# A change to a kernel

A Trainium2 kernel in Tile. Each change is traced through the code before it is run; then its result is given, and at the end why.

## The inputs

From the reference program:

~~~python
D_MODEL = 1024
BATCH = 1
SEQ = 512
DEPTH = 2
N_A = DEPTH // 2
N_B = DEPTH - N_A
Q_BLOCK = 128
RMS_EPS = 1e-6
FOX_HEADS = 16
FOX_HEAD_DIM = D_MODEL // FOX_HEADS
FOX_WIDTH = FOX_HEADS * FOX_HEAD_DIM
MLA_HEADS = 16
MLA_NOPE = 64
MLA_ROPE = 32
MLA_V = 64
KV_RANK = 4 * MLA_V
Q_RANK = 12 * MLA_V
ROPE_THETA = 10000.0
D_FF = ((8 * D_MODEL // 3 + 255) // 256) * 256
kernel_name = "yoco_fox_mla_hybrid"
_drawn_inputs = setup_inputs
def setup_inputs(seed: int = 0) -> dict:
    key = jax.random.key(seed)
    ks = jax.random.split(key, 24)
    def nrm(k, shape, fan_in):
        return jax.random.normal(k, shape, jnp.float32) * (fan_in ** -0.5)
    def gain(k, shape):
        return 1.0 + 0.02 * jax.random.normal(k, shape, jnp.float32)
    x = jax.random.normal(ks[0], (BATCH, SEQ, D_MODEL), jnp.float32)
    positions = jnp.broadcast_to(jnp.arange(SEQ, dtype=jnp.int32), (BATCH, SEQ))
    return {
        "x": x,
        "positions": positions,
        "attn_norm": gain(ks[1], (DEPTH, D_MODEL)),
        "ffn_norm": gain(ks[2], (DEPTH, D_MODEL)),
        "w_gate": nrm(ks[3], (DEPTH, D_MODEL, D_FF), D_MODEL),
        "w_up": nrm(ks[4], (DEPTH, D_MODEL, D_FF), D_MODEL),
        "w_down": nrm(ks[5], (DEPTH, D_FF, D_MODEL), D_FF),
        "fox_w_in": nrm(ks[6], (N_A, D_MODEL, 3 * FOX_WIDTH + FOX_HEADS), D_MODEL),
        "fox_b_f": 3.0 + 0.5 * jax.random.normal(ks[7], (N_A, FOX_HEADS), jnp.float32),
        "fox_w_o": nrm(ks[8], (N_A, FOX_WIDTH, D_MODEL), FOX_WIDTH),
        "kv_norm": gain(ks[9], (D_MODEL,)),
        "w_kv_a": nrm(ks[10], (D_MODEL, KV_RANK + MLA_ROPE), D_MODEL),
        "ckv_norm": gain(ks[11], (KV_RANK,)),
        "w_uk": nrm(ks[12], (KV_RANK, MLA_HEADS, MLA_NOPE), KV_RANK),
        "w_uv": nrm(ks[13], (KV_RANK, MLA_HEADS, MLA_V), KV_RANK),
        "mla_w_dq": nrm(ks[14], (N_B, D_MODEL, Q_RANK), D_MODEL),
        "cq_norm": gain(ks[15], (N_B, Q_RANK)),
        "mla_w_uq": nrm(ks[16], (N_B, Q_RANK, MLA_HEADS * (MLA_NOPE + MLA_ROPE)), Q_RANK),
        "mla_w_o": nrm(ks[17], (N_B, MLA_HEADS * MLA_V, D_MODEL), MLA_HEADS * MLA_V),
        "final_norm": gain(ks[18], (D_MODEL,)),
    }
def setup_inputs(seed=0):
    import zlib
    import numpy as np
    out = dict(_drawn_inputs(seed))
    spreads = {}
    factors = {'attn_norm': 4.637,
     'ffn_norm': 2.735,
     'kv_norm': 8.0,
     'ckv_norm': 8.0,
     'cq_norm': 8.0,
     'final_norm': 2.908}
    for name, (base, spread) in spreads.items():
        noise = np.random.default_rng([zlib.crc32(name.encode()), seed]).standard_normal(out[name].shape)
        drawn = base * np.exp(spread * noise) if base else spread * noise
        out[name] = __import__('jax').numpy.asarray(drawn.astype(out[name].dtype))
    for name, factor in factors.items():
        out[name] = (out[name] * factor).astype(out[name].dtype)
    return out
~~~

## The kernel

This version passes the check below. Parts that the changes do not touch are left out, as marked.

~~~python
import math
from contextlib import ExitStack
import concourse.bass as bass
import concourse.tile as tile
from concourse import mybir
from concourse.masks import make_identity
from concourse._compat import with_exitstack
F32 = mybir.dt.float32
F32R = mybir.dt.float32r
BF16 = mybir.dt.bfloat16
I32 = mybir.dt.int32
AF = mybir.ActivationFunctionType
ALU = mybir.AluOpType
AX = mybir.AxisListType
P = 128
S = 512
NB = S // P
D = 1024
KT = D // P
FF = 2816
FT = FF // P
H = 16
NPAIR = H // 2
HD = 64
FOXW = H * HD
NOPE = 64
ROPE = 32
QW = NOPE + ROPE
KVR = 256
QR = 768
QT = QR // P
EPS = 1e-6
BIG = 1e30
CH = 1152
RND = 1.5 * 2.0 ** 23
TWO_PI = 2.0 * math.pi
def _two_pi_parts():
    import numpy as np
    parts, rest = [], TWO_PI
    for _ in range(3):
        m, e = math.frexp(rest)
        p = math.floor(math.ldexp(m, 12)) * math.ldexp(1.0, e - 12)
        parts.append(float(np.float32(p)))
        rest -= p
    parts.append(float(np.float32(rest)))
    return parts
# ... lines 47 to 54 left out
):
    nc = tc.nc
    PE, ACT, DVE, POOL, SP = nc.tensor, nc.scalar, nc.vector, nc.gpsimd, nc.sync
    const = ctx.enter_context(tc.tile_pool(name="const", bufs=1))
    wp = ctx.enter_context(tc.tile_pool(name="wp", bufs=3))
    big = ctx.enter_context(tc.tile_pool(name="big", bufs=2))
    tmp = ctx.enter_context(tc.tile_pool(name="tmp", bufs=4))
    small = ctx.enter_context(tc.tile_pool(name="small", bufs=8))
    PS = bass.MemoryType.PSUM
    ps_mm = ctx.enter_context(tc.tile_pool(name="ps_mm", bufs=2, space=PS))
    ps_s = ctx.enter_context(tc.tile_pool(name="ps_s", bufs=3, space=PS))
    ps_t = ctx.enter_context(tc.tile_pool(name="ps_t", bufs=2, space=PS))
    ps_o = ctx.enter_context(tc.tile_pool(name="ps_o", bufs=1, space=PS))
    def bank(pool, name):
        return pool.tile([P, 512], F32, name=name, tag="bank")
    dense_i = [0]
    def dense_bank():
        dense_i[0] += 1
        return bank(ps_mm if dense_i[0] % 5 < 2 else ps_s, "dn")
    def tmp_tile(name):
        return tmp.tile([P, 512], F32, name=name, tag="tmp")
    def kslice(w, c0, c1, k0=0, k1=None):
        v = w.rearrange("(k p) c -> p k c", p=P)
        return v[:, k0:(v.shape[1] if k1 is None else k1), c0:c1]
    def plain(n, shared=False):
        def f(stage, hi, lo):
            for a in range(0, n, 512):
                b = min(a + 512, n)
                ACT.copy(out=hi[:, a:b], in_=stage[:, a:b])
                (POOL if shared and a else DVE).tensor_tensor(
                    out=lo[:, a:b], in0=stage[:, a:b], in1=hi.bitcast(F32)[:, a:b], op=ALU.subtract)
        return f
    def gained(nk, nc_, gcol):
        def f(stage, hi, lo):
            for k in range(nk):
                sl = slice(k * nc_, (k + 1) * nc_)
                ACT.activation(out=hi[:, sl], in_=stage[:, sl], func=AF.Copy, scale=gcol(k))
                DVE.scalar_tensor_tensor(out=lo[:, sl], in0=stage[:, sl], scalar=gcol(k),
                                         in1=hi.bitcast(F32)[:, sl], op0=ALU.mult, op1=ALU.subtract)
        return f
    ACT_QUEUE = ("uk", "uq", "uv")
# ... lines 96 to 99 left out
    def spec(key, dmas, split):
        specs.append((key, dmas, split))
    def _dma(i):
        st = wp.tile([P, CH], F32, name="wstage", tag="ws", bufs=2)
# ... lines 104 to 114 left out
    def _split(i):
        hi = wp.tile([P, CH], F32R, name="whi", tag="wh")
        lo = wp.tile([P, CH], F32R, name="wlo", tag="wl")
        specs[i][2](stages.pop(i), hi, lo)
        splits[i] = (hi, lo)
    def advance(i):
        while ctr["dma"] < min(i + 3, len(specs)):
            while ctr["split"] < ctr["dma"] - 1:
                _split(ctr["split"])
                ctr["split"] += 1
            _dma(ctr["dma"])
            ctr["dma"] += 1
        while ctr["split"] < min(i + 2, len(specs)):
            _split(ctr["split"])
            ctr["split"] += 1
    def getw(key):
        i = ctr["get"]
        assert specs[i][0] == key, (specs[i][0], key)
        advance(i)
        ctr["get"] += 1
        return splits.pop(i)
    FOX_PAIRS = [6, 7, 0, 1, 2, 3, 4, 5]
    FOX_QUADS = [3, 0, 1, 2]
    def spec_cols(key, w, c0, n=P, nk=KT, gain=None, shared=False):
        spec(key, [(0, (nk, n), kslice(w, c0, c0 + n))],
             plain(nk * n, shared) if gain is None else gained(nk, n, gain))
    w_in = fox_w_in[0]
    def spec_fox_qk(pp):
        spec_cols(("q", pp), w_in, pp * P, shared=True)
        spec_cols(("k", pp), w_in, FOXW + pp * P, shared=True)
    def spec_fox_v(qd):
        n = 272 if qd == 3 else 256
        for hf in range(2):
            c0 = 2 * FOXW + qd * 256
            spec(("v", qd, hf), [(0, (4, n), kslice(w_in, c0, c0 + n, 4 * hf, 4 * hf + 4))],
                 plain(4 * n, qd != 3))
# ... lines 151 to 161 left out
    def spec_ffn_up(l):
        for m in range(FT):
            spec_cols(("g", l, m), w_gate[l], m * P)
            spec_cols(("u", l, m), w_up[l], m * P)
    DK = [(0, 8), (8, 15), (15, 22)]
    spec_ffn_up(0)
    for m in range(KT):
        for k0, k1 in DK:
            spec(("d", 0, m, k0), [(0, (k1 - k0, P), kslice(w_down[0], m * P, (m + 1) * P, k0, k1))],
                 plain((k1 - k0) * P))
    gain_t = const.tile([P, P], F32, name="gain_t")
    def gcol(base):
        return lambda k: gain_t[:, base + k:base + k + 1]
    G_ATTN, G_FFN, G_KV, G_CKV, G_CQ = 0, 16, 32, 40, 42
    for hf in range(2):
        spec(("kva", hf), [(0, (4, KVR + ROPE), kslice(w_kv_a, 0, KVR + ROPE, 4 * hf, 4 * hf + 4))],
             gained(4, KVR + ROPE, gcol(G_KV + 4 * hf)))
    for m in range(QT):
        spec_cols(("dq", m), mla_w_dq[0], m * P, gain=gcol(G_ATTN + 8))
    uk_f = w_uk.rearrange("r h d -> r (h d)")
    uv_f = w_uv.rearrange("r h d -> r (h d)")
    def spec_uk(pp):
        spec_cols(("uk", pp), uk_f, pp * P, nk=2)
    def spec_uv(qd):
        spec_cols(("uv", qd), uv_f, qd * 256, n=256, nk=2)
    def spec_uq(qd):
        for hf_ in range(2):
            spec(("uq", qd, hf_), [(0, (3, 4 * QW), kslice(mla_w_uq[0], qd * 4 * QW, (qd + 1) * 4 * QW,
                                                          3 * hf_, 3 * hf_ + 3))], plain(3 * 4 * QW))
    spec_uk(0)
    spec_uq(0)
    spec_uv(0)
    for i in range(NPAIR):
        qd = i // 2
        if i % 2 == 0:
            spec_uk(i + 1)
            if qd < 3:
                spec_uq(qd + 1)
        elif qd < 3:
            spec_uk(i + 1)
            spec_uv(qd + 1)
    for m in range(KT):
        spec_cols(("mwo", m), mla_w_o[0], m * P)
    spec_ffn_up(1)
    for hf in range(2):
        for k in range(0, FT, 2):
            spec(("d1", hf, k), [(0, (2, 512), kslice(w_down[1], hf * 512, hf * 512 + 512, k, k + 2))], plain(1024))
    ident = const.tile([P, P], F32, name="ident")
# ... lines 210 to 212 left out
    def load_gains(base, src):
        ACT.dma_start(out=grow[base:base + src.shape[0], 0:P], in_=src)
    warm = tmp.tile([P, S], BF16, name="warm", tag="tmp")
    DVE.memset(warm, 0.0)
    idle = small.tile([P, 1], F32, name="idle", tag="idle", bufs=1)
    POOL.memset(idle, 0.0)
    def preload(func, after):
        ACT.activation(out=idle, in_=after, func=func, scale=0.0)
    preload(AF.Exp, idle)
    def gain_columns(lo, hi):
        pg = bank(ps_o, "pg")
        if lo == G_ATTN:
            for _ in range(9):
                PE.matmul(pg, lhsT=warm[:, 0:P], rhs=warm, start=True, stop=True)
        PE.transpose(pg[:, 0:P], grow[:, 0:P], ident)
        DVE.tensor_copy(out=gain_t[:, lo:hi], in_=pg[:, lo:hi])
    SP.dma_start(out=grow[0:16, 0:P], in_=attn_norm.rearrange("l (k p) -> (l k) p", p=P))
    xtok = big.tile([P, NB, D], F32, name="xtok", tag="big")
# ... lines 231 to 239 left out
    mask = const.tile([P, S], F32, name="mask")
# ... lines 241 to 243 left out
    ones = const.tile([P, 1], F32, name="ones")
    POOL.memset(ones, 1.0)
    h_all = const.tile([P, KT, S], F32, name="h_all")
    hT = [h_all[:, k, :] for k in range(KT)]
    class Rms:
        def __init__(self, n, width, eps=EPS):
            self.n, self.width, self.eps, self.i = n, width, eps, 0
            self.acc = tmp_tile("acc")
        def add(self, src):
            if self.i == 0:
                ACT.activation(out=self.acc, in_=src, func=AF.Square)
            else:
                sq = tmp_tile("sq")
                ACT.activation(out=sq, in_=src, func=AF.Square)
                (DVE if self.i == self.n - 1 else POOL).tensor_tensor(out=self.acc, in0=self.acc, in1=sq, op=ALU.add)
            self.i += 1
        def finish(self):
            ss = bank(ps_o, "ss")
            for b in range(NB):
                PE.matmul(ss[:, b:b + 1], lhsT=self.acc[:, b * P:(b + 1) * P], rhs=ones,
                          start=(b == 0), stop=(b == NB - 1))
            return rsqrt_col(ss[:, 0:NB], self.width)
    def rsqrt_col(ssum, width):
        v = small.tile([P, NB], F32, name="ms", tag="ms", bufs=2)
        y = small.tile([P, NB], F32, name="inv_col", tag="icol", bufs=4)
        t = small.tile([P, NB], F32, name="nt", tag="nt", bufs=2)
        DVE.tensor_scalar(out=v, in0=ssum, scalar1=1.0 / width, scalar2=EPS, op0=ALU.mult, op1=ALU.add)
        DVE.tensor_scalar(out=y.bitcast(I32), in0=v.bitcast(I32), scalar1=-0.5, scalar2=float(0x5F3759DF),
                          op0=ALU.mult, op1=ALU.add)
        DVE.tensor_scalar(out=v, in0=v, scalar1=-0.5, scalar2=None, op0=ALU.mult)
        for _ in range(3):
# ... lines 275 to 278 left out
    def to_row(col, scale=1.0):
        yb = tmp_tile("yb").rearrange("p (b c) -> p b c", b=NB)
        DVE.tensor_copy(out=yb, in_=col.rearrange("p (b o) -> p b o", o=1).broadcast_to([P, NB, P]))
        pr = bank(ps_o, "pr")
        for b in range(NB):
            PE.transpose(pr[:, b * P:(b + 1) * P], yb[:, b, :], ident)
        row = const.tile([P, S], F32, name="inv_row", tag="inv_row", bufs=2)
        ACT.activation(out=row, in_=pr, func=AF.Copy, scale=scale)
        return row
    def mm3(o, wh, wl, xh, xl, start, stop):
        PE.matmul(o, lhsT=wh, rhs=xh, start=start, stop=False)
        PE.matmul(o, lhsT=wh, rhs=xl, start=False, stop=False)
        PE.matmul(o, lhsT=wl, rhs=xh, start=False, stop=stop)
    def kview(t, n=P):
        return t[:, :(t.shape[1] // n) * n].rearrange("p (k c) -> p k c", c=n)
    def dense(o, wt, xs, ks, first, last):
        wh, wl = kview(wt[0]), kview(wt[1])
        for i, k in enumerate(ks):
            mm3(o, wh[:, k, :], wl[:, k, :], xs[:, 0, k, :], xs[:, 1, k, :],
                first and i == 0, last and i == len(ks) - 1)
    def gained_split(dst, k, src, g):
        if g is None:
            ACT.copy(out=dst[:, 0, k, :], in_=src)
            DVE.tensor_tensor(out=dst[:, 1, k, :], in0=src, in1=dst.bitcast(F32)[:, 0, k, :], op=ALU.subtract)
        else:
            ACT.activation(out=dst[:, 0, k, :], in_=src, func=AF.Copy, scale=g)
            DVE.scalar_tensor_tensor(out=dst[:, 1, k, :], in0=src, scalar=g, in1=dst.bitcast(F32)[:, 0, k, :],
                                     op0=ALU.mult, op1=ALU.subtract)
    def new_xs(name):
        return big.tile([P, 2, KT, S], F32R, name=name, tag="big")
    PT_A = [(0, 0), (0, 1), (0, 2), (0, 3)]
    PT_B = [(1, 1), (1, 2), (1, 3)]
    PT_C = [(3, 3), (2, 2), (2, 3)]
    PV_BLK = [(0, 4, 0), (1, 8, 1), (2, 2, 2), (3, 0, 2)]
    POFF = [0, 128, 384, 768]
    T_FIRST = ((PT_A, 4), (PT_B, 8))
    T_LAST = ((PT_C, 1),)
    class Attn:
        def __init__(self, pool):
            self.pool = pool
            self.pt = [pool.tile([P, 11 * P], F32R, name=f"pt{i}") for i in range(2)]
            for t in self.pt:
                POOL.memset(t.bitcast(F32)[:, 0:P], 0.0)
        def scores(self, passes):
            sA, sB, sC = (bank(ps_s, "s") for _ in range(3))
            self.views = []
            for qb, (t, off, n) in enumerate(((sA, 0, 256), (sA, 256, 256), (sB, 0, 384), (sC, 0, 512))):
                for i, (a, b) in enumerate(passes):
                    PE.matmul(t[:, off:off + n], lhsT=a[:, qb * P:(qb + 1) * P], rhs=b[:, 0:n],
                              start=(i == 0), stop=(i == len(passes) - 1))
                self.views.append(t[:, off:off + (qb + 1) * P])
        def softmax(self):
            self.p = self.pool.tile([P, 10 * P], F32, name="p", tag="p", bufs=1)
            ssum = small.tile([P, NB], F32, name="ssum", tag="ssum", bufs=2)
            nm = small.tile([P, NB], F32, name="nm", tag="nm", bufs=2)
            rs = small.tile([P, NB], F32, name="rs", tag="rs", bufs=2)
# ... lines 335 to 349 left out
        def transposes(self, which):
            for blks, c0 in which:
                t = bank(ps_o if blks is PT_C else ps_t, "t")
                for i, (kb, qb) in enumerate(blks):
                    PE.transpose(t[:, i * P:(i + 1) * P],
                                 self.p[:, POFF[qb] + kb * P:POFF[qb] + (kb + 1) * P], ident)
                n = len(blks) * P
                sl = slice(c0 * P, c0 * P + n)
                ACT.copy(out=self.pt[0][:, sl], in_=t[:, :n])
                DVE.tensor_tensor(out=self.pt[1][:, sl], in0=t[:, :n], in1=self.pt[0].bitcast(F32)[:, sl],
                                  op=ALU.subtract)
        def values(self, v, oraw, hb):
            o = bank(ps_o, "o")
            mms = [(kb, blk, q0, part) for kb, blk, q0 in PV_BLK for part in range(2)]
            for i, (kb, blk, q0, part) in enumerate(mms):
                n = S - q0 * P
                PE.matmul(o[:, q0 * P:S], lhsT=v(kb), rhs=self.pt[part][:, blk * P:blk * P + n],
                          start=(i == 0), stop=(i == len(mms) - 1))
            ot = tmp_tile("ot")
            ACT.copy(out=ot[0:64], in_=o[64:128])
            DVE.tensor_tensor(out=oraw[hb * 64:hb * 64 + 64], in0=o[0:64], in1=ot[0:64], op=ALU.add)
    def distribute(fills, steps, at):
        share = sum(c for c, _ in steps) / len(at)
        done = 0.0
        for c, f in steps:
            fills.setdefault(at[min(int((done + 0.5 * c) / share), len(at) - 1)], []).append(f)
            done += c
    def attention(att, order, passes, v, oT, fills):
        n_heads = 2 * len(order)
        att.scores(passes(0))
        att.softmax()
        for f in fills.get(-1, []):
            f()
        for n in range(n_heads):
            p, hb = divmod(n, 2)
            more = n + 1 < n_heads
            if more:
                att.scores(passes(n + 1))
            att.transposes(T_FIRST)
            att.transposes(T_LAST)
            if more:
                att.softmax()
            for f in fills.get(n, []):
                f()
            if hb == 0:
                oraw = tmp_tile("oraw")
            att.values(v(n), oraw, hb)
            if hb == 1:
                pp = order[p]
                ACT.copy(out=oT[:, 0, pp, :], in_=oraw)
                (POOL if more else DVE).tensor_tensor(
                    out=oT[:, 1, pp, :], in0=oraw, in1=oT.bitcast(F32)[:, 0, pp, :], op=ALU.subtract)
        for f in fills.get(n_heads, []):
            f()
    def out_step(prefix, opened, oT, order, m, c0, c1):
        def go():
            if m not in opened:
                opened[m] = getw((prefix, m)), bank(ps_mm if m < 2 else ps_s, "wo"), 0
            w, o, done = opened[m]
            dense(o, w, oT, order[c0:c1], done == 0, False)
            opened[m] = w, o, c1
        return go
    def v_unit(key, src, nk, halves, V, new_v, col, extra=None):
        steps = []
        st = {}
        n = 272 if extra else 256
        def go(hf, ks, b):
            if "w" not in st or st["hf"] != hf:
                st["w"] = getw(key(hf))
                st["hf"] = hf
                if not V:
                    V.extend(new_v())
            if hf == 0 and extra:
                st[b] = (dense_bank(), 0)
            elif hf == 0:
                st[b] = (st[b - 1][0] if b % 2 else bank(ps_mm, "vv"), (b % 2) * 256)
            wh = st["w"][0][:, :len(ks) * n].rearrange("p (k c) -> p k c", c=n)
            wl = st["w"][1][:, :len(ks) * n].rearrange("p (k c) -> p k c", c=n)
            t, off = st[b]
            first = hf == 0 and off == 0
            last = hf == halves - 1 and (extra or off == 256)
            for i, k in enumerate(ks):
                xh = src[:, 0, k, b * P:(b + 1) * P]
                xl = src[:, 1, k, b * P:(b + 1) * P]
                f, l = i == 0, i == len(ks) - 1
                PE.matmul(t[:, off:off + n], lhsT=xh, rhs=wh[:, i, :], start=first and f, stop=False)
                PE.matmul(t[:, off:off + n], lhsT=xh, rhs=wl[:, i, :], start=False, stop=False)
                PE.matmul(t[:, off:off + n], lhsT=xl, rhs=wh[:, i, :], start=False, stop=bool(last and l))
            if hf == halves - 1 and (extra or off == 256):
                for bb in ([b] if extra else [b - 1, b]):
                    tt, oo = st[bb]
                    for pr in range(2):
                        pv = tt[:, oo + pr * P:oo + (pr + 1) * P].rearrange("p (h d) -> p h d", h=2)
                        if col is None:
                            ACT.copy(out=V[pr][:, bb, :, 0:64], in_=pv)
                            DVE.tensor_tensor(out=V[pr][:, bb, :, 64:128], in0=pv,
                                              in1=V[pr].bitcast(F32)[:, bb, :, 0:64], op=ALU.subtract)
                        else:
                            c = col[:, bb:bb + 1]
                            ACT.activation(out=V[pr][:, bb, :, 0:64], in_=pv, func=AF.Copy, scale=c)
                            DVE.scalar_tensor_tensor(out=V[pr][:, bb, :, 64:128], in0=pv, scalar=c,
                                                     in1=V[pr].bitcast(F32)[:, bb, :, 0:64],
                                                     op0=ALU.mult, op1=ALU.subtract)
                    if extra:
                        extra(bb, tt[:, 256:272])
        per = nk // halves
        for hf in range(halves):
            for b in range(NB):
                ks = list(range(hf * per, (hf + 1) * per))
                steps.append((per * 3 * 0.109, lambda hf=hf, ks=ks, b=b: go(hf, ks, b)))
        return steps
    xs = new_xs("xs_fox")
    ssx = small.tile([P, NB, 2], F32, name="ssx", tag="ssx", bufs=1)
    xps = [ps_t, ps_t, ps_s, ps_s, ps_s, ps_o, ps_mm, ps_t]
    xbanks = []
    def keep(k):
        if k in (1, 2, 3, 4):
            DVE.tensor_copy(out=hT[k], in_=xbanks[k])
        else:
            ACT.copy(out=hT[k], in_=xbanks[k])
    def square(b):
        for hf in range(2):
            v = xtok[:, b, hf * 512:(hf + 1) * 512]
            jk = tmp_tile("junk")
            if b < 1:
                POOL.tensor_tensor(out=jk, in0=v, in1=v, op=ALU.mult)
                DVE.tensor_reduce(out=ssx[:, b, hf:hf + 1], in_=jk, axis=AX.X, op=ALU.add)
            else:
                ACT.activation(out=jk, in_=v, func=AF.Square, accum_out=ssx[:, b, hf:hf + 1])
    ET = mybir.EngineType
    with tc.manual_schedule(engines={ET.Activation, ET.DVE}):
# ... lines 481 to 497 left out
        sx = small.tile([P, NB], F32, name="sx", tag="ssum", bufs=2)
        DVE.tensor_tensor(out=sx, in0=ssx[:, :, 0], in1=ssx[:, :, 1], op=ALU.add)
        icol = rsqrt_col(sx, D)
        irow = to_row(icol)
    with ExitStack() as fx:
        fpool = fx.enter_context(tc.tile_pool(name="fox", bufs=1))
        qk = [fpool.tile([P, 4, S], F32R, name=f"qk{i}") for i in range(3)]
# ... lines 505 to 509 left out
        load_gains(G_CKV, ckv_norm.rearrange("(k p) -> k p", p=P))
        load_gains(G_CQ, cq_norm[0].rearrange("(k p) -> k p", p=P))
        gain_columns(G_FFN, G_CQ + QT)
        irow8 = fpool.tile([P, S], F32, name="irow8")
        POOL.tensor_scalar(out=irow8, in0=irow, scalar1=-HD ** -0.5, scalar2=1.0, op0=ALU.mult, op1=ALU.mult)
        bfr = fpool.tile([P, H], F32, name="bfr")
        ACT.dma_start(out=bfr, in_=fox_b_f.broadcast_to([P, H]))
        fl = fpool.tile([P, NB, H], F32, name="fl")
        frows = fpool.tile([P, S], F32R, name="frows")
        att = Attn(fpool)
        def vtiles():
            return [fpool.tile([P, NB, 2, P], F32R, name="v", tag="v", bufs=4) for _ in range(2)]
        def decay_rows(dst, head):
            fr = frows.bitcast(F32)
            SP.dma_start(out=dst[66:68, 2, :], in_=fr[head:head + 33:32, :])
            SP.dma_start(out=dst[64:66, 3, :], in_=fr[64 + head:64 + head + 33:32, :])
        def qk_units(pp, seq):
            steps = []
            for w, key in enumerate(("q", "k")):
                st = {}
                for c in range(4):
                    def go(c=c, w=w, key=key, st=st):
                        if c == 0:
                            st["w"] = getw((key, pp))
                            st["o"] = bank(ps_mm, "qkp")
                        dense(st["o"], st["w"], xs, [2 * c, 2 * c + 1], c == 0, c == 3)
                        if c == 3:
                            f = tmp_tile("qf")
                            DVE.tensor_tensor(out=f, in0=st["o"], in1=irow8 if w == 0 else irow, op=ALU.mult)
                            hl = fpool.tile([P, 2, S], F32R, name="hl", tag="hl", bufs=2)
                            ACT.copy(out=hl[:, 0, :], in_=f)
                            DVE.tensor_tensor(out=hl[:, 1, :], in0=f, in1=hl.bitcast(F32)[:, 0, :], op=ALU.subtract)
                            hf = hl.bitcast(F32)
                            for hb in range(2):
                                head = 2 * pp + hb
                                dst = qk[(2 * seq + hb) % 3].bitcast(F32)
                                r = slice(hb * 64, hb * 64 + 64)
                                if w == 0:
                                    SP.dma_start(out=dst[0:64, 0:3:2, :], in_=hf[r, 0:1, :].broadcast_to([64, 2, S]))
                                    SP.dma_start(out=dst[64:128, 0, :], in_=hf[r, 1, :])
                                else:
                                    SP.dma_start(out=dst[0:64, 1:4:2, :], in_=hf[r, :, :])
                                    SP.dma_start(out=dst[64:128, 1, :], in_=hf[r, 0, :])
                                    if seq:
                                        decay_rows(dst, head)
                    steps.append((6 * 0.216, go))
            return steps
        def run(steps):
            for _, f in steps:
                f()
        def fextra(b, ps):
            DVE.scalar_tensor_tensor(out=fl[:, b, :], in0=ps, scalar=icol[:, b:b + 1], in1=bfr,
                                     op0=ALU.mult, op1=ALU.add)
        def forget_rows():
            n = NB * H
            f2 = fl.rearrange("p b h -> p (b h)")
            w = [fpool.tile([P, n], F32, name=f"fw{i}") for i in range(4)]
# ... lines 567 to 589 left out
            def cumulate():
                pc = bank(ps_o, "pc")
                for b in range(NB):
                    PE.matmul(pc[:, b * P:S], lhsT=lfp[:, b, :], rhs=tri[:, 0:S - b * P], start=(b == 0), stop=(b == NB - 1))
                fh = tmp.tile([P, S], F32R, name="fh", tag="tmp")
                ACT.copy(out=fh, in_=pc)
                DVE.tensor_tensor(out=frows, in0=pc, in1=fh.bitcast(F32), op=ALU.subtract)
                for r in (0, 64):
                    ACT.copy(out=frows[r:r + 32], in_=pc[r:r + 32])
            return cumulate
        vts = {q: [] for q in range(4)}
# ... lines 601 to 611 left out
        oT = new_xs("oT_fox")
        wo_open = {}
        fills = {}
        for p in range(1, NPAIR):
            steps = qk_units(FOX_PAIRS[p], p)
            if p in (3, 5):
                qd = (p + 1) // 2
                steps += v_unit(lambda hf, q_=FOX_QUADS[qd]: ("v", q_, hf), xs, KT, 2, vts[qd], vtiles, icol)
            distribute(fills, steps, [-1, 0] if p == 1 else [2 * p - 3, 2 * p - 2])
        for at, m, c0, c1 in ((13, 0, 0, 6), (14, 1, 0, 6), (15, 0, 6, 7), (15, 1, 6, 7), (15, 2, 0, 2), (16, 2, 2, 5)):
            fills.setdefault(at, []).append(out_step("fwo", wo_open, oT, FOX_PAIRS, m, c0, c1))
        def fox_passes(n):
            t = qk[n % 3]
            return [(t[:, 0, :], t[:, 1, :]), (t[:, 2, :], t[:, 3, :])]
        attention(att, FOX_PAIRS, fox_passes,
                  lambda n: (lambda kb: vts[n // 4][n // 2 % 2][:, kb, n % 2, :]), oT, fills)
    def out_proj(prefix, oT, opened, ks, gain):
        xs2 = new_xs("xs")
        rms = Rms(KT, D)
        for m in range(KT):
            if m in opened:
                w, o, done = opened[m]
                dense(o, w, oT, ks[done:], False, True)
            else:
                w, o = getw((prefix, m)), dense_bank()
                dense(o, w, oT, ks, True, True)
            DVE.tensor_tensor(out=hT[m], in0=o, in1=hT[m], op=ALU.add)
            gained_split(xs2, m, hT[m], gain(m))
            rms.add(hT[m])
        return xs2, rms
    def ffn_in(l, xs2, rms, actA, actB, beside=None):
        def aview(m, part):
            return actA[:, part, m, :] if m < 8 else actB[:, part, m - 8, :]
# ... lines 645 to 669 left out
    xs, rms = out_proj("fwo", oT, wo_open, FOX_PAIRS, gcol(G_FFN))
    rope_c = const.tile([P, S], F32, name="rope_c")
    rope_s = const.tile([P, S], F32, name="rope_s")
    def rope_tables():
        pi_ = tmp.tile([P, S], I32, name="pi_", tag="tmp")
        ACT.dma_start(out=pi_, in_=positions.broadcast_to([P, S]))
        fr = small.tile([P, 1], F32, name="fr", tag="fr", bufs=1)
        ACT.dma_start(out=fr, in_=inv_freq)
        sg = small.tile([P, 1], F32, name="sg", tag="sg", bufs=1)
        c1, c2, c3, c4 = _two_pi_parts()
        r, n, nh = rope_s, rope_c, tmp_tile("nh")
        DVE.tensor_copy(out=r, in_=pi_)
        DVE.tensor_scalar(out=r, in0=r, scalar1=fr, scalar2=None, op0=ALU.mult)
        DVE.tensor_scalar(out=n, in0=r, scalar1=1.0 / TWO_PI, scalar2=RND, op0=ALU.mult, op1=ALU.add)
        DVE.tensor_scalar(out=n, in0=n, scalar1=RND, scalar2=None, op0=ALU.subtract)
        DVE.tensor_scalar(out=nh, in0=n, scalar1=RND * 2048.0, scalar2=RND * 2048.0, op0=ALU.add, op1=ALU.subtract)
        DVE.tensor_tensor(out=n, in0=n, in1=nh, op=ALU.subtract)
# ... lines 687 to 689 left out
        DVE.tensor_scalar(out=r, in0=r, scalar1=math.pi - 1e-6, scalar2=-math.pi + 1e-6, op0=ALU.min, op1=ALU.max)
        DVE.tensor_scalar(out=n, in0=r, scalar1=-1.0, scalar2=None, op0=ALU.mult)
        DVE.tensor_tensor(out=n, in0=n, in1=r, op=ALU.min)
        DVE.tensor_scalar(out=n, in0=n, scalar1=math.pi / 2, scalar2=None, op0=ALU.add)
# ... lines 694 to 698 left out
        DVE.tensor_scalar(out=rope_s, in0=rope_s, scalar1=sg, scalar2=None, op0=ALU.mult)
    SWAP = [(i + 16) % 32 for i in range(32)]
    with ExitStack() as fx:
        actA = new_xs("actA0")
        ap = fx.enter_context(tc.tile_pool(name="act0", bufs=1))
        actB = ap.tile([P, 2, FT - 8, S], F32R, name="actB0")
        aview = ffn_in(0, xs, rms, actA, actB)
        rope_tables()
        xs = new_xs("xs_mla")
        rms = Rms(KT, D)
        for m in range(KT):
            o = dense_bank()
            for k0, k1 in DK:
                w = getw(("d", 0, m, k0))
                wh, wl = kview(w[0]), kview(w[1])
                for k in range(k0, k1):
                    mm3(o, wh[:, k - k0, :], wl[:, k - k0, :], aview(k, 0), aview(k, 1), k == 0, k == FT - 1)
            DVE.tensor_tensor(out=hT[m], in0=o, in1=hT[m], op=ALU.add)
            gained_split(xs, m, hT[m], None)
            rms.add(hT[m])
    with ExitStack() as fx:
        mp = fx.enter_context(tc.tile_pool(name="mla", bufs=1))
        qk = [mp.tile([P, 4, S], F32R, name=f"mqk{i}") for i in range(3)]
        kr = mp.tile([P, S], F32R, name="kr")
        att = Attn(mp)
        cc = big.tile([P, 2, KT, S], F32R, name="cc", tag="big")
        def mvt():
            return [mp.tile([P, NB, 2, P], F32R, name="mv", tag="mv", bufs=3) for _ in range(2)]
        kvb = [dense_bank() for _ in range(NB)]
        for hf in range(2):
            w = getw(("kva", hf))
            wh, wl = kview(w[0], KVR + ROPE), kview(w[1], KVR + ROPE)
            for b in range(NB):
                o = kvb[b][:, 0:KVR + ROPE]
                for i in range(4):
                    xh = xs[:, 0, 4 * hf + i, b * P:(b + 1) * P]
                    xl = xs[:, 1, 4 * hf + i, b * P:(b + 1) * P]
                    PE.matmul(o, lhsT=xh, rhs=wh[:, i, :], start=(hf == 0 and i == 0), stop=False)
                    PE.matmul(o, lhsT=xh, rhs=wl[:, i, :], start=False, stop=False)
                    PE.matmul(o, lhsT=xl, rhs=wh[:, i, :], start=False, stop=(hf == 1 and i == 3))
            if hf == 0:
                hcol = rms.finish()
        hrow = to_row(hcol)
        cf = mp.tile([P, 2, S], F32, name="ckv", tag="hl", bufs=3)
        ckv = cf.rearrange("p t (b c) -> p (t b) c", c=KVR)
        kro = tmp_tile("kro").rearrange("p (b c) -> p b c", b=NB)
        ssk = small.tile([P, NB], F32, name="ssk", tag="ssk", bufs=1)
        for b in range(NB):
            ACT.activation(out=ckv[:, b, :], in_=kvb[b][:, 0:KVR], func=AF.Copy, scale=hcol[:, b:b + 1])
            DVE.tensor_scalar(out=kro[:, b, 0:ROPE], in0=kvb[b][:, KVR:KVR + ROPE], scalar1=hcol[:, b:b + 1],
                              scalar2=None, op0=ALU.mult)
            jk = tmp_tile("junk")
            ACT.activation(out=jk[:, 0:KVR], in_=ckv[:, b, :], func=AF.Square, accum_out=ssk[:, b:b + 1])
        ccol = rsqrt_col(ssk, KVR)
        preload(AF.Exp, ccol[:, 0:1])
        for b in range(NB):
            POOL.tensor_scalar(out=ckv[:, b, :], in0=ckv[:, b, :], scalar1=ccol[:, b:b + 1], scalar2=1.0,
                               op0=ALU.mult, op1=ALU.mult)
        def feature_major():
            t = bank(ps_o, "kt")
            for b in range(NB):
                PE.transpose(t[0:ROPE, b * P:(b + 1) * P], kro[:, b, 0:ROPE], ident)
            krf = tmp_tile("krf")
            ACT.copy(out=krf[0:ROPE], in_=t[0:ROPE])
            for m in range(2):
                t = bank(ps_t, "ct")
                for b in range(NB):
                    PE.transpose(t[:, b * P:(b + 1) * P], ckv[:, b, m * P:(m + 1) * P], ident)
                gained_split(cc, 6 + m, t, gcol(G_CKV)(m))
            rope_keys(krf)
        def rope_keys(krf):
            r = slice(0, ROPE)
            sw = tmp_tile("sw")
            DVE.stream_shuffle(sw[r], krf[r], SWAP)
            POOL.tensor_tensor(out=sw[r], in0=sw[r], in1=rope_s[r], op=ALU.mult)
            DVE.tensor_tensor(out=krf[r], in0=krf[r], in1=rope_c[r], op=ALU.mult)
            DVE.tensor_tensor(out=krf[r], in0=krf[r], in1=sw[r], op=ALU.add)
            krs = mp.tile([P, 2, S], F32R, name="krs", tag="rr", bufs=1)
            ACT.copy(out=krs[r, 0, :], in_=krf[r])
            DVE.tensor_tensor(out=krs[r, 1, :], in0=krf[r], in1=krs.bitcast(F32)[r, 0, :], op=ALU.subtract)
            for q in range(2):
                SP.dma_start(out=kr.bitcast(F32)[q * 64:(q + 1) * 64, :],
                             in_=krs.bitcast(F32)[r, q:q + 1, :].broadcast_to([ROPE, 2, S]))
        for m in range(QT):
            w = getw(("dq", m))
            o = dense_bank()
            dense(o, w, xs, range(KT), True, True)
            if m == 0:
                rq = Rms(QT, QR)
            if m == 1:
                feature_major()
            c = tmp_tile("cq")
            DVE.tensor_tensor(out=c, in0=o, in1=hrow, op=ALU.mult)
            gained_split(cc, m, c, gcol(G_CQ)(m))
            rq.add(c)
        state = {}
        early = [ps_mm, ps_s, ps_s, ps_o]
        def mbank(name):
            return bank(early.pop(0) if early else ps_mm, name)
        def k_unit(pp):
            def go():
                w = getw(("uk", pp))
                o = mbank("uk")
                wh, wl = kview(w[0]), kview(w[1])
                for k in range(2):
                    mm3(o, wh[:, k, :], wl[:, k, :], cc[:, 0, 6 + k, :], cc[:, 1, 6 + k, :], k == 0, k == 1)
                hl = mp.tile([P, 2, S], F32R, name="hl", tag="hl", bufs=3)
                ACT.copy(out=hl[:, 0, :], in_=o)
                DVE.tensor_tensor(out=hl[:, 1, :], in0=o, in1=hl.bitcast(F32)[:, 0, :], op=ALU.subtract)
                for hb in range(2):
                    dst = qk[(2 * pp + hb) % 3].bitcast(F32)
                    r = slice(hb * 64, hb * 64 + 64)
                    src = hl.bitcast(F32)[r].rearrange("p (o t) c -> p o t c", o=1).broadcast_to([64, 2, 2, S])
                    SP.dma_start(out=dst[:, 1:3, :], in_=src)
            return [(6 * 0.216, go)]
        def to_heads(pp):
            hl, rr = state[("q", pp)].bitcast(F32), state["rr"].bitcast(F32)
            for hb in range(2):
                dst = qk[(2 * pp + hb) % 3].bitcast(F32)
                j = (2 * pp + hb) % 4
                for q in range(2):
                    SP.dma_start(out=dst[q * 64:(q + 1) * 64, 3, :], in_=rr[j * ROPE:(j + 1) * ROPE])
                SP.dma_start(out=dst[:, 0, :], in_=hl[hb * 64:hb * 64 + 64])
        def uq_unit(qd, t, done):
            st = {}
            def go(c):
                if c == 0:
                    st["o"] = mbank("uq")
                if ("uq", qd, c) not in state:
                    state["uq", qd, c] = getw(("uq", qd, c))
                w = state["uq", qd, c]
                wh = w[0].rearrange("p (k c) -> p k c", k=3)
                wl = w[1].rearrange("p (k c) -> p k c", k=3)
                for j in range(3):
                    k = 3 * c + j
                    mm3(st["o"], wh[:, j, t * P:(t + 1) * P], wl[:, j, t * P:(t + 1) * P],
                        cc[:, 0, k, :], cc[:, 1, k, :], k == 0, k == QT - 1)
                if c == 1:
                    done(st["o"])
            return [(9 * 0.216, lambda c=c: go(c)) for c in range(2)]
        def nope_unit(qd, t):
            pp = 2 * qd + t
            def done(o):
                f = tmp_tile("qf")
                DVE.tensor_tensor(out=f, in0=o, in1=state["qrow"], op=ALU.mult)
                hl = mp.tile([P, 2, S], F32R, name="hl", tag="hl", bufs=3)
                ACT.copy(out=hl[:, 0, :], in_=f)
                DVE.tensor_tensor(out=hl[:, 1, :], in0=f, in1=hl.bitcast(F32)[:, 0, :], op=ALU.subtract)
                state[("q", pp)] = hl
            return uq_unit(qd, t, done)
        def rope_unit(qd):
            def done(o):
                raw = tmp_tile("qr")
                ACT.copy(out=raw, in_=o)
                sw = tmp_tile("sw")
                DVE.stream_shuffle(sw, raw, SWAP)
                POOL.tensor_tensor(out=sw, in0=sw, in1=rope_s, op=ALU.mult)
                DVE.tensor_tensor(out=raw, in0=raw, in1=rope_c, op=ALU.mult)
                DVE.tensor_tensor(out=raw, in0=raw, in1=sw, op=ALU.add)
                rr = mp.tile([P, 2, S], F32R, name="rr", tag="rr", bufs=1)
                ACT.copy(out=rr[:, 0, :], in_=raw)
                DVE.tensor_tensor(out=rr[:, 1, :], in0=raw, in1=rr.bitcast(F32)[:, 0, :], op=ALU.subtract)
                state["rr"] = rr
            return uq_unit(qd, 2, done)
        def uv_unit(qd, V):
            return v_unit(lambda hf: ("uv", qd), cc[:, :, 6:8, :], 2, 1, V, mvt, None)
        vts = {q: [] for q in range(4)}
        rope0 = rope_unit(0)
        run(k_unit(0) + rope0[:1])
        qrow = to_row(rq.finish(), -QW ** -0.5)
        state["qrow"] = qrow
        DVE.tensor_tensor(out=rope_s, in0=rope_s, in1=qrow, op=ALU.mult)
        DVE.tensor_tensor(out=rope_c, in0=rope_c, in1=qrow, op=ALU.mult)
        run(rope0[1:])
        run(nope_unit(0, 0))
        to_heads(0)
        run(uv_unit(0, vts[0]) + nope_unit(0, 1))
        oT = new_xs("oT_mla")
        wo_open = {}
        fills = {}
        steps_f = lambda steps: [f for _, f in steps]
        for p in range(1, NPAIR):
            qd = p // 2
            steps = [(0.0, lambda p=p: to_heads(p))] + k_unit(p)
            if p == 7:
                fills[11] = steps_f(steps) + fills[11]
                break
            if p % 2 == 1:
# ... lines 887 to 896 left out
        for at, m, c0, c1 in ((12, 0, 0, 4), (13, 0, 4, 6), (13, 1, 0, 2), (14, 1, 2, 6), (15, 0, 6, 7), (15, 1, 6, 7),
                              (15, 2, 0, 2), (16, 2, 2, 5)):
            fills.setdefault(at, []).append(out_step("mwo", wo_open, oT, range(NPAIR), m, c0, c1))
        def mla_passes(n):
            t = qk[n % 3]
            return [(t[:, 0, :], t[:, 1, :]), (t[:, 0, :], t[:, 2, :]), (t[:, 3, :], kr)]
        attention(att, list(range(NPAIR)), mla_passes,
                  lambda n: (lambda kb: vts[n // 4][n // 2 % 2][:, kb, n % 2, :]), oT, fills)
    xs, rms = out_proj("mwo", oT, wo_open, range(NPAIR), gcol(G_FFN + 8))
    with ExitStack() as fx:
        actA = new_xs("actA1")
        ap = fx.enter_context(tc.tile_pool(name="act1", bufs=1))
        actB = ap.tile([P, 2, FT - 8, S], F32R, name="actB1")
        def token_major(m):
            k = m - 4
            if k not in range(KT):
                return
            t = bank(ps_t, "ht")
            for b in range(NB):
                PE.transpose(t[:, b * P:(b + 1) * P], hT[k][:, b * P:(b + 1) * P], ident)
            ACT.copy(out=hT[k], in_=t)
        aview = ffn_in(1, xs, rms, actA, actB, token_major)
        fn = ap.tile([P, D], F32, name="fn")
        ACT.dma_start(out=fn, in_=final_norm.rearrange("(o d) -> o d", o=1).broadcast_to([P, D]))
        ssf = small.tile([P, NB, 2], F32, name="ssf", tag="ssx", bufs=1)
        root = small.tile([P, NB], F32, name="root", tag="root", bufs=1)
        rows = [h_all[:, hf * 4:hf * 4 + 4, :] for hf in range(2)]
        fnv = fn.rearrange("p (f a c) -> p f a c", f=2, a=4)
        for hf in range(2):
            banks = [dense_bank() for _ in range(NB)]
            J = 3
# ... lines 928 to 954 left out
            for b in range(NB if hf == 1 else 0):
                v = rows[hf][:, :, b * P:(b + 1) * P]
                r = root[:, b:b + 1]
                ms = small.tile([P, 1], F32, name="ms1", tag="ms1", bufs=2)
                t1 = small.tile([P, 1], F32, name="t1", tag="t1", bufs=2)
# ... lines 960 to 973 left out
_INS = ['x', 'positions', 'attn_norm', 'ffn_norm', 'w_gate', 'w_up', 'w_down', 'fox_w_in', 'fox_b_f', 'fox_w_o',
        'kv_norm', 'w_kv_a', 'ckv_norm', 'w_uk', 'w_uv', 'mla_w_dq', 'cq_norm', 'mla_w_uq', 'mla_w_o', 'final_norm']
def _inv_freq():
    import numpy as np
    f = (10000.0 ** (-np.arange(16, dtype=np.float64) * 2.0 / 32.0)).astype(np.float32)
    return np.ascontiguousarray(np.tile(f, 8).reshape(P, 1))
def kernel(**inputs):
# ... lines 981 to 990 left out
    for name, a in host.items():
        arrays[f"in_{name}"] = a
        args.append(nc.dram_tensor(f"in_{name}", a.shape, mybir.dt.from_np(a.dtype), kind="ExternalInput").ap())
    args.append(nc.dram_tensor("out_0", (1, S, D), F32, kind="ExternalOutput").ap())
# ... lines 995 to 999 left out
~~~

## The check

Each version is built for the chip and then run in the instruction-level simulator with its race detector on. The run must end, and the outputs must be finite and agree with the reference within bounds. A version can fail by a data race, a semaphore race, a deadlock, NaN or inf, wrong values, a read of memory that it has not written, or a refusal by the build. The simulator fills memory that was never written with NaN and refuses most reads of bytes that still belong to an earlier tile. Tile gives a tile its slot at its first write; tiles of one tag take their slots in the order in which the code first writes them, while other ready work may be reordered; a deadlock over slots is found when the kernel is built. The race detector takes semaphore waits and drains, with what follows from them, as order. Queue order serves between TensorE's matmuls and transposes, except in the row-tile case below; on another engine it does not order a compute instruction's write after an earlier compute instruction's read, whatever the distance. It also counts as data races, when nothing orders them, two engines on one PSUM bank and 32-partition quadrant, reads included; two matmuls from different row tiles of one tiling mode into one bank and quadrant; and two Pool instructions in which different Q7 cores both read or both write the same 16 partitions, the cores being counted from each operand's start partition. A wait on an engine's compute instruction covers its earlier compute instructions. Most reads of SBUF or PSUM bytes last written under another tensor's name are refused, padding included.

## Change 1, to the kernel above

~~~diff
--- before.py
+++ after.py
@@ -173,11 +173,11 @@
     def gcol(base):
         return lambda k: gain_t[:, base + k:base + k + 1]
     G_ATTN, G_FFN, G_KV, G_CKV, G_CQ = 0, 16, 32, 40, 42
+    for m in range(QT):
+        spec_cols(("dq", m), mla_w_dq[0], m * P, gain=gcol(G_ATTN + 8))
     for hf in range(2):
         spec(("kva", hf), [(0, (4, KVR + ROPE), kslice(w_kv_a, 0, KVR + ROPE, 4 * hf, 4 * hf + 4))],
              gained(4, KVR + ROPE, gcol(G_KV + 4 * hf)))
-    for m in range(QT):
-        spec_cols(("dq", m), mla_w_dq[0], m * P, gain=gcol(G_ATTN + 8))
     uk_f = w_uk.rearrange("r h d -> r (h d)")
     uv_f = w_uv.rearrange("r h d -> r (h d)")
     def spec_uk(pp):
@@ -188,8 +188,8 @@
         for hf_ in range(2):
             spec(("uq", qd, hf_), [(0, (3, 4 * QW), kslice(mla_w_uq[0], qd * 4 * QW, (qd + 1) * 4 * QW,
                                                           3 * hf_, 3 * hf_ + 3))], plain(3 * 4 * QW))
+    spec_uq(0)
     spec_uk(0)
-    spec_uq(0)
     spec_uv(0)
     for i in range(NPAIR):
         qd = i // 2
@@ -436,20 +436,21 @@
                 PE.matmul(t[:, off:off + n], lhsT=xh, rhs=wl[:, i, :], start=False, stop=False)
                 PE.matmul(t[:, off:off + n], lhsT=xl, rhs=wh[:, i, :], start=False, stop=bool(last and l))
             if hf == halves - 1 and (extra or off == 256):
-                for bb in ([b] if extra else [b - 1, b]):
+                if col is None:
+                    for pr in range(2):
+                        pv = t.rearrange("p (b r h d) -> p r b h d", b=2, r=2, h=2)[:, pr]
+                        bs = slice(b - 1, b + 1)
+                        ACT.copy(out=V[pr][:, bs, :, 0:64], in_=pv)
+                        DVE.tensor_tensor(out=V[pr][:, bs, :, 64:128], in0=pv,
+                                          in1=V[pr].bitcast(F32)[:, bs, :, 0:64], op=ALU.subtract)
+                for bb in ([] if col is None else [b] if extra else [b - 1, b]):
                     tt, oo = st[bb]
-                    for pr in range(2):
-                        pv = tt[:, oo + pr * P:oo + (pr + 1) * P].rearrange("p (h d) -> p h d", h=2)
-                        if col is None:
-                            ACT.copy(out=V[pr][:, bb, :, 0:64], in_=pv)
-                            DVE.tensor_tensor(out=V[pr][:, bb, :, 64:128], in0=pv,
-                                              in1=V[pr].bitcast(F32)[:, bb, :, 0:64], op=ALU.subtract)
-                        else:
-                            c = col[:, bb:bb + 1]
-                            ACT.activation(out=V[pr][:, bb, :, 0:64], in_=pv, func=AF.Copy, scale=c)
-                            DVE.scalar_tensor_tensor(out=V[pr][:, bb, :, 64:128], in0=pv, scalar=c,
-                                                     in1=V[pr].bitcast(F32)[:, bb, :, 0:64],
-                                                     op0=ALU.mult, op1=ALU.subtract)
+                    pv = tt[:, oo:oo + 256].rearrange("p (h d) -> p h d", h=4)
+                    c = col[:, bb:bb + 1]
+                    ACT.activation(out=V[0][:, bb, :, 0:64], in_=pv, func=AF.Copy, scale=c)
+                    DVE.scalar_tensor_tensor(out=V[0][:, bb, :, 64:128], in0=pv, scalar=c,
+                                             in1=V[0].bitcast(F32)[:, bb, :, 0:64],
+                                             op0=ALU.mult, op1=ALU.subtract)
                     if extra:
                         extra(bb, tt[:, 256:272])
         per = nk // halves
@@ -518,7 +519,7 @@
         frows = fpool.tile([P, S], F32R, name="frows")
         att = Attn(fpool)
         def vtiles():
-            return [fpool.tile([P, NB, 2, P], F32R, name="v", tag="v", bufs=4) for _ in range(2)]
+            return [fpool.tile([P, NB, 4, P], F32R, name="v", tag="v", bufs=2)]
         def decay_rows(dst, head):
             fr = frows.bitcast(F32)
             SP.dma_start(out=dst[66:68, 2, :], in_=fr[head:head + 33:32, :])
@@ -624,7 +625,7 @@
             t = qk[n % 3]
             return [(t[:, 0, :], t[:, 1, :]), (t[:, 2, :], t[:, 3, :])]
         attention(att, FOX_PAIRS, fox_passes,
-                  lambda n: (lambda kb: vts[n // 4][n // 2 % 2][:, kb, n % 2, :]), oT, fills)
+                  lambda n: (lambda kb: vts[n // 4][0][:, kb, n % 4, :]), oT, fills)
     def out_proj(prefix, oT, opened, ks, gain):
         xs2 = new_xs("xs")
         rms = Rms(KT, D)
@@ -724,6 +725,18 @@
         cc = big.tile([P, 2, KT, S], F32R, name="cc", tag="big")
         def mvt():
             return [mp.tile([P, NB, 2, P], F32R, name="mv", tag="mv", bufs=3) for _ in range(2)]
+        for m in range(QT):
+            w = getw(("dq", m))
+            o = dense_bank()
+            dense(o, w, xs, range(KT), True, True)
+            if m == 0:
+                hcol = rms.finish()
+                hrow = to_row(hcol)
+                rq = Rms(QT, QR)
+            c = tmp_tile("cq")
+            DVE.tensor_tensor(out=c, in0=o, in1=hrow, op=ALU.mult)
+            gained_split(cc, m, c, gcol(G_CQ)(m))
+            rq.add(c)
         kvb = [dense_bank() for _ in range(NB)]
         for hf in range(2):
             w = getw(("kva", hf))
@@ -736,9 +749,7 @@
                     PE.matmul(o, lhsT=xh, rhs=wh[:, i, :], start=(hf == 0 and i == 0), stop=False)
                     PE.matmul(o, lhsT=xh, rhs=wl[:, i, :], start=False, stop=False)
                     PE.matmul(o, lhsT=xl, rhs=wh[:, i, :], start=False, stop=(hf == 1 and i == 3))
-            if hf == 0:
-                hcol = rms.finish()
-        hrow = to_row(hcol)
+        qcol = rq.finish()
         cf = mp.tile([P, 2, S], F32, name="ckv", tag="hl", bufs=3)
         ckv = cf.rearrange("p t (b c) -> p (t b) c", c=KVR)
         kro = tmp_tile("kro").rearrange("p (b c) -> p b c", b=NB)
@@ -766,6 +777,10 @@
                     PE.transpose(t[:, b * P:(b + 1) * P], ckv[:, b, m * P:(m + 1) * P], ident)
                 gained_split(cc, 6 + m, t, gcol(G_CKV)(m))
             rope_keys(krf)
+            rope_rows()
+        def rope_rows():
+            DVE.tensor_tensor(out=rope_s, in0=rope_s, in1=state["qrow"], op=ALU.mult)
+            DVE.tensor_tensor(out=rope_c, in0=rope_c, in1=state["qrow"], op=ALU.mult)
         def rope_keys(krf):
             r = slice(0, ROPE)
             sw = tmp_tile("sw")
@@ -779,22 +794,12 @@
             for q in range(2):
                 SP.dma_start(out=kr.bitcast(F32)[q * 64:(q + 1) * 64, :],
                              in_=krs.bitcast(F32)[r, q:q + 1, :].broadcast_to([ROPE, 2, S]))
-        for m in range(QT):
-            w = getw(("dq", m))
-            o = dense_bank()
-            dense(o, w, xs, range(KT), True, True)
-            if m == 0:
-                rq = Rms(QT, QR)
-            if m == 1:
-                feature_major()
-            c = tmp_tile("cq")
-            DVE.tensor_tensor(out=c, in0=o, in1=hrow, op=ALU.mult)
-            gained_split(cc, m, c, gcol(G_CQ)(m))
-            rq.add(c)
         state = {}
         early = [ps_mm, ps_s, ps_s, ps_o]
         def mbank(name):
             return bank(early.pop(0) if early else ps_mm, name)
+        qrow = to_row(qcol, -QW ** -0.5)
+        state["qrow"] = qrow
         def k_unit(pp):
             def go():
                 w = getw(("uk", pp))
@@ -849,7 +854,10 @@
         def rope_unit(qd):
             def done(o):
                 raw = tmp_tile("qr")
-                ACT.copy(out=raw, in_=o)
+                if qd == 0:
+                    DVE.tensor_tensor(out=raw, in0=o, in1=state["qrow"], op=ALU.mult)
+                else:
+                    ACT.copy(out=raw, in_=o)
                 sw = tmp_tile("sw")
                 DVE.stream_shuffle(sw, raw, SWAP)
                 POOL.tensor_tensor(out=sw, in0=sw, in1=rope_s, op=ALU.mult)
@@ -863,16 +871,10 @@
         def uv_unit(qd, V):
             return v_unit(lambda hf: ("uv", qd), cc[:, :, 6:8, :], 2, 1, V, mvt, None)
         vts = {q: [] for q in range(4)}
-        rope0 = rope_unit(0)
-        run(k_unit(0) + rope0[:1])
-        qrow = to_row(rq.finish(), -QW ** -0.5)
-        state["qrow"] = qrow
-        DVE.tensor_tensor(out=rope_s, in0=rope_s, in1=qrow, op=ALU.mult)
-        DVE.tensor_tensor(out=rope_c, in0=rope_c, in1=qrow, op=ALU.mult)
-        run(rope0[1:])
-        run(nope_unit(0, 0))
+        run(nope_unit(0, 0) + rope_unit(0))
         to_heads(0)
-        run(uv_unit(0, vts[0]) + nope_unit(0, 1))
+        feature_major()
+        run(nope_unit(0, 1) + k_unit(0) + uv_unit(0, vts[0]))
         oT = new_xs("oT_mla")
         wo_open = {}
         fills = {}
~~~

### Trace

1. Hunks in order.
 - Specs: the `dq` specs move before `kva`, and `spec_uq(0)` moves before `spec_uk(0)`.
 - `v_unit`: with `col is None`, one ACT copy and one DVE subtract cover two blocks `bs`. With `col`, one pair covers four heads in `V[0]`.
 - `vtiles`: one tile [P, NB, 4, P] with bufs=2, and the attention lambda indexes `n % 4`.
 - MLA: the `dq` loop moves before `kvb`. `rms.finish()` and `to_row(hcol)` move into m == 0, and `qcol = rq.finish()` follows the kva loop.
 - `feature_major` gains `rope_rows()`, which scales the rope tables. `qrow` is made earlier. `rope_unit(0)` multiplies raw by qrow itself.
 - Run order is now nope(0,0), rope(0), `to_heads(0)`, `feature_major()`, nope(0,1), k_unit(0), uv(0).
 - Tags touched include `wh`/`wl`, `tmp`, `hl`, `rr`, `icol`, `big`, and bank tags in ps_mm, ps_s, ps_o, ps_t.

2. Weight order. Does `assert specs[i][0] == key` hold? Gets run dq0..5, kva0, kva1, uq(0,0), uq(0,1), uk0, uv0. The first two uq gets come from nope(0,0) at c = 0 and 1, and `state["uq", qd, c]` serves rope(0) and nope(0,1). The specs now read the same, so the assert holds.

3. `wh`, 3 slots. Call uq(0,0) index a. `getw(a+1)` splits up to a+2, so a, a+1 and a+2 fill three slots. The next split, a+3, comes in `getw(a+2)` inside k_unit(0). In code that follows nope(0,1), the last reader of a and a+1, so the slots free without a cycle.

4. V layout. Old fox V was 4 tiles of 4·2·128·4 = 4096 bytes per partition. New is 2 of 8192, the same total. `pv` for fox is [P, 4, 64] against `V[0][:, bb, :, 0:64]`, also [P, 4, 64]. Head n of a quad was tile `n // 2 % 2`, column `n % 2`; now it is column `n % 4`, the same head. For MLA, `t` as (b r h d) puts block b at column 256b and pair r at 128r, matching the old `oo + pr * P`. Output [P, 2, 2, 64] matches. DVE reads one PSUM input and V from SBUF, within the Trainium skill's limit of one PSUM tensor input for VectorE.

5. Dense banks. `dense_i` advances by 6 for dq and 4 for kvb, ten in all as before. Any five consecutive draws take 2 from ps_mm and 3 from ps_s, so four live kvb banks fit. The `rms.finish`, `to_row` and `rq.finish` banks are in ps_o, one after another, each read out before the next. k_unit(0) now takes the fourth `early` entry, ps_o, after `kt` has been copied out. That closes.

6. Values of the first rope. In the old order qrow was folded into the tables before rope(0). Now raw carries qrow, which varies along the token axis and is equal on every partition, so `stream_shuffle` over partitions commutes with it. `rope_keys` still sees unscaled tables, because `rope_rows()` is called after it. Later quads use scaled tables and `ACT.copy`. The values agree.

7. `hl`, 3 slots: `cf`, nope(0,0), nope(0,1), then k_unit(0) can reuse cf's slot. cf is last read by the `ct` transposes in `feature_major`, earlier in code. `tmp`, 4 slots: kro stays held through qf, qr and sw, but qf and yb free by themselves. `icol`: hcol, qcol and ccol fit in 4. `big`: cc takes actA0's slot after the down projection, and oT comes after xs's last reads. These close.

8. `rr`, one slot. Two tiles use it: `krs = mp.tile([P, 2, S], F32R, name="krs", tag="rr", bufs=1)` in rope_keys and `rr = mp.tile([P, 2, S], F32R, name="rr", tag="rr", bufs=1)` in rope_unit. In the old order krs came first, was read by two DMAs into kr and freed before rr. Now rope(0) writes rr first, and `feature_major()` writes krs afterwards. Is rr finished by then?

9. Readers of rr for qd = 0. `to_heads(pp)` reads `rr[j * ROPE:(j + 1) * ROPE]` with `j = (2 * pp + hb) % 4`. to_heads(0) reads j = 0, 1, before feature_major. j = 2, 3 are read by to_heads(1), which appears only in `steps = [(0.0, lambda p=p: to_heads(p))] + k_unit(p)` for p = 1, feeding the attention fills. Part of that distribution is left out, but the earliest place a fill is run is `fills.get(-1, [])`, after `att.scores(passes(0))`. So rr's release waits for to_heads(1), and krs's first write, `ACT.copy(out=krs[r, 0, :], ...)`, waits for that release.

10. Can to_heads(1) be hoisted ahead of krs, as other ready work? For hb = 0 the target is `qk[2]`, which is free. For hb = 1 the target is `qk[3 % 3]` = qk[0], and the DMA writes `dst[q * 64:(q + 1) * 64, 3, :]`. Head 0's scores read qk[0] through `(t[:, 3, :], kr)`, earlier in code, so this write must follow those matmuls. They read `kr`, written only by the two SP DMAs from krs.

11. The ring is then: krs first write ← release of rr ← to_heads(1) hb = 1 into qk[0] ← head 0's scores ← kr ← krs. Every link is a data dependency or the single slot, so no reordering breaks it. The unseen lines could change the fill index, but every index lies after head 0's scores.

12. Weighing. Steps 2 to 7 close. Step 11 is certain on every schedule and is met at the build, where slot deadlocks are found. No earlier refusal shows in the printed lines. The expected failure is a deadlock over the `rr` slot.

Verdict before the run: it deadlocks (chance of passing: 3 in 100).

### Result

The version deadlocked.

~~~text
DeadlockException: Deadlock detected!
Tile krs_6002 (needed by I-6003, InstTensorCopy from kernel.py::792) is waiting for a slot of tag 'rr' of pool 'mla' (bufs=1); all of that tag's slots are held by rr_5967.
Tile s_6204 (needed by I-6207, InstMatmult from kernel.py::327) is waiting for a slot of tag 'bank' of pool 'ps_s' (bufs=3); all of that tag's slots are held by s_6094, s_6095, s_6096.
Tile hl_6372 (needed by I-6373, InstTensorCopy from kernel.py::811) is waiting for a slot of tag 'hl' (without tag= or offset=, a tile's tag is its name) of pool 'mla' (bufs=3); all of that tag's slots are held by hl_6030, hl_6154, hl_6281.
Tile vv_6479 (needed by I-6480, InstMatmult from kernel.py::435) is waiting for a slot of tag 'bank' of pool 'ps_mm' (bufs=2); all of that tag's slots are held by uk_6365, uq_6377.
Tile whi_6613 (needed by I-6615, InstTensorCopy from kernel.py::83) is waiting for a slot of tag 'wh' of pool 'wp' (bufs=3); all of that tag's slots are held by whi_6361, whi_6473, whi_6590.
Tile wstage_6630 (needed by I-6631, InstDMACopy from kernel.py::114) is waiting for a slot of tag 'ws' of pool 'wp' (bufs=2); all of that tag's slots are held by wstage_6588, wstage_6611.
If the tiles on a line above must be live at the same time, raise bufs= for their tag or give some of them another tag.
  line 997, in kernel: with tile.TileContext(nc) as tc:
~~~

## Trying a fix

Steps 8 to 11 found this fault: krs_6002 waits for the single `rr` slot held by rr_5967; the other five lines queue behind it. A repair can part krs from rr without reordering; the equal-sized `hl` tag with `bufs=3` does so without a further slot.

~~~diff
--- before.py
+++ after.py
@@ -789,5 +789,5 @@
             DVE.tensor_tensor(out=krf[r], in0=krf[r], in1=rope_c[r], op=ALU.mult)
             DVE.tensor_tensor(out=krf[r], in0=krf[r], in1=sw[r], op=ALU.add)
-            krs = mp.tile([P, 2, S], F32R, name="krs", tag="rr", bufs=1)
+            krs = mp.tile([P, 2, S], F32R, name="krs", tag="hl", bufs=3)
             ACT.copy(out=krs[r, 0, :], in_=krf[r])
             DVE.tensor_tensor(out=krs[r, 1, :], in0=krf[r], in1=krs.bitcast(F32)[r, 0, :], op=ALU.subtract)
~~~

First writes under `hl` become cf, nope(0,0), krs, nope(0,1), k_unit(0). The first three fill the slots; nope(0,1) can take cf's after the `ct` transposes, and k_unit(0) can take the slot that to_heads(0) frees. krs is freed by its two DMAs into kr, which wait for no score. The size is 4096 bytes per partition, so space is unchanged. The regrouped V copies and the left-out fills remain the smaller risks. Chance of passing: 88 in 100.

The patched version passed the check.

The run confirms that giving `krs` an `hl` slot removes the ring with the new run order kept; no chip ran the patched version. It cures the fault for the check. It gives up some slack: `hl` serves one more tile, so nope(0,1) waits for one of three earlier tiles to be released. A tag of its own for `krs` would part the tiles too, at 4096 more bytes per partition. It was not run, and it may not fit: the printed tiles live in this section already come to about 205 KiB per partition, of the roughly 208 KiB that the Trainium skill's SBUF page calls usable. No run tested the regrouped V copies alone.

## Why change 1 failed

The check's description says that a slot is given at a tile's first write. It is free again only after the last use of the tile that holds it, and the message shows `krs` waiting for the slot that `rr` still holds. The older order protected these lines by running `feature_major()` in the `dq` loop, so that `krs` had been copied into `kr` before any `rr` was written.

On a chip. The build stops while the instructions are being ordered, so no program exists and nothing reaches a chip.

The trace in hindsight. The forecast was right, by the right cause. Steps 8 to 11 decided it and hold. The message confirms the slot pair; the rest of the ring comes from the code. Recounted values hold: four `hl` uses over three slots in the failing version, V at 4 × 4096 = 2 × 8192 bytes, 6 + 4 dense banks. Step 9 rested partly on left-out lines for the fill's index, and limited its claim to the earliest fill point. The pass of the patched version, which adds `krs` as a fifth early use of `hl`, shows that the places in steps 2 to 7 do not fail the check.

To carry over. When the first writes of tiles that share a tag are reordered, find for each tile the earlier ones that hold all of the tag's slots. List every reader of those, including reads deferred into later fills, and check whether the release it needs depends on its own result.
